# A change to a kernel

A Trainium2 kernel in Tile. Each change is traced through the code before it is run; then its result is given, and at the end why.

## The inputs

From the reference program:

~~~python
D_MODEL = 1024
BATCH = 1
SEQ = 1024
DEPTH = 2
N_A_LAYERS = DEPTH // 2
N_B_LAYERS = DEPTH - N_A_LAYERS
HG_HEADS = 8
HG_DIM = D_MODEL // HG_HEADS
HG_CHUNK = 32
SW_Q_HEADS = 16
SW_KV_HEADS = 4
SW_HEAD_DIM = D_MODEL // SW_Q_HEADS
SW_GROUP = SW_Q_HEADS // SW_KV_HEADS
SW_WINDOW = 128
REL_BUCKETS = 32
REL_MAX_DIST = 128
FFN_DIM = 2816
CONV_WIDTH = 3
ALPHA = (2.0 * DEPTH) ** 0.25
BETA = (8.0 * DEPTH) ** -0.25
LN_EPS = 1e-5
RMS_EPS = 1e-6
kernel_name = "yoco_hgrn2_swa_sink_convffn"
_drawn_inputs = setup_inputs
def setup_inputs(seed: int = 0) -> dict:
    key = jax.random.key(seed)
    ks = jax.random.split(key, 24)
    D, F = D_MODEL, FFN_DIM
    kv_dim = SW_KV_HEADS * SW_HEAD_DIM
    nrm = jax.random.normal
    x = nrm(ks[0], (BATCH, SEQ, D), jnp.float32)
    hgrn_w_in = nrm(ks[1], (N_A_LAYERS, D, 4 * D), jnp.float32) * D ** -0.5
    hgrn_w_in = hgrn_w_in.at[..., 2 * D:3 * D].multiply(BETA)
    hgrn_lb_logits = nrm(ks[2], (N_A_LAYERS + 1, D), jnp.float32) * 0.5
    hgrn_gnorm_w = 1.0 + 0.02 * nrm(ks[3], (N_A_LAYERS, HG_DIM), jnp.float32)
    hgrn_w_out = nrm(ks[4], (N_A_LAYERS, D, D), jnp.float32) * D ** -0.5 * BETA
    swa_w_q = nrm(ks[5], (N_B_LAYERS, D, D), jnp.float32) * D ** -0.5
    swa_sinks = nrm(ks[6], (N_B_LAYERS, SW_Q_HEADS), jnp.float32) * 0.5
    swa_w_out = nrm(ks[7], (N_B_LAYERS, D, D), jnp.float32) * D ** -0.5 * BETA
    shared_w_kv = nrm(ks[8], (D, 2 * kv_dim), jnp.float32) * D ** -0.5
    shared_w_kv = shared_w_kv.at[:, kv_dim:].multiply(BETA)
    rel_bias = nrm(ks[9], (REL_BUCKETS, SW_Q_HEADS), jnp.float32) * 0.5
    ffn_w_in = nrm(ks[10], (DEPTH, D, 2 * F), jnp.float32) * D ** -0.5 * BETA
    ffn_conv_w = nrm(ks[11], (DEPTH, CONV_WIDTH, 2 * F), jnp.float32) * CONV_WIDTH ** -0.5
    ffn_conv_b = nrm(ks[12], (DEPTH, 2 * F), jnp.float32) * 0.02
    ffn_w_out = nrm(ks[13], (DEPTH, F, D), jnp.float32) * F ** -0.5 * BETA
    ln_mix_g = 1.0 + 0.02 * nrm(ks[14], (DEPTH, D), jnp.float32)
    ln_mix_b = 0.02 * nrm(ks[15], (DEPTH, D), jnp.float32)
    ln_ffn_g = 1.0 + 0.02 * nrm(ks[16], (DEPTH, D), jnp.float32)
    ln_ffn_b = 0.02 * nrm(ks[17], (DEPTH, D), jnp.float32)
    return {"x": x, "hgrn_w_in": hgrn_w_in, "hgrn_lb_logits": hgrn_lb_logits,
            "hgrn_gnorm_w": hgrn_gnorm_w, "hgrn_w_out": hgrn_w_out,
            "swa_w_q": swa_w_q, "swa_sinks": swa_sinks, "swa_w_out": swa_w_out,
            "shared_w_kv": shared_w_kv, "rel_bias": rel_bias,
            "ffn_w_in": ffn_w_in, "ffn_conv_w": ffn_conv_w, "ffn_conv_b": ffn_conv_b,
            "ffn_w_out": ffn_w_out, "ln_mix_g": ln_mix_g, "ln_mix_b": ln_mix_b,
            "ln_ffn_g": ln_ffn_g, "ln_ffn_b": ln_ffn_b}
def setup_inputs(seed=0):
    import zlib
    import numpy as np
    out = dict(_drawn_inputs(seed))
    spreads = {}
    factors = {'hgrn_lb_logits': 4.483,
     'hgrn_gnorm_w': 25.717,
     'swa_sinks': 37.944,
     'rel_bias': 4.733,
     'ffn_conv_b': 8.0}
    for name, (base, spread) in spreads.items():
        noise = np.random.default_rng([zlib.crc32(name.encode()), seed]).standard_normal(out[name].shape)
        drawn = base * np.exp(spread * noise) if base else spread * noise
        out[name] = __import__('jax').numpy.asarray(drawn.astype(out[name].dtype))
    for name, factor in factors.items():
        out[name] = (out[name] * factor).astype(out[name].dtype)
    return out
~~~

## The kernel

This version passes the check below. Parts that the changes do not touch are left out, as marked.

~~~python
from contextlib import ExitStack, nullcontext
import numpy as np
import concourse.bass as bass
import concourse.tile as tile
from concourse import mybir
from concourse._compat import with_exitstack
from concourse.masks import make_identity
F32 = mybir.dt.float32
F32R = mybir.dt.float32r
U8 = mybir.dt.uint8
AF = mybir.ActivationFunctionType
ALU = mybir.AluOpType
P = 128
S = 1024
D = 1024
NB = S // P
KC = D // P
BL = 32
NH = 8
FF = 2816
NF = FF // P
ALPHA = float(4.0 ** 0.25)
LN_EPS = 1e-5
RMS_EPS = 1e-6
NEG = -3.0e38
BUCKETS = (list(range(16)) + [16] * 3 + [17] * 2 + [18] * 3 + [19] * 3 + [20] * 4 + [21] * 4
# ... lines 27 to 45 left out
class Order:
    def __init__(self):
        self.t = 0.0
        self.chains = []
    def spawn(self, gen, delay=0.0):
        task = [self.t + delay, gen]
        self.chains.append(task)
        return task
    def step(self, task):
        try:
            wait = next(task[1])
            task[0] = self.t + wait
        except StopIteration:
            task[1] = None
            self.chains.remove(task)
    def tick(self):
        for task in sorted(self.chains, key=lambda k: k[0]):
            if task[0] <= self.t:
                self.step(task)
    def finish(self, tasks):
        for task in tasks:
            while task[1] is not None:
                self.step(task)
@with_exitstack
def trunk(ctx: ExitStack, tc: tile.TileContext, a: dict, out: bass.AP):
    nc = tc.nc
    PS = bass.MemoryType.PSUM
    od = Order()
    EN = mybir.EngineType
    cp = ctx.enter_context(tc.tile_pool(name="cp", bufs=1))
    sm = ctx.enter_context(tc.tile_pool(name="sm", bufs=2))
    mmp = ctx.enter_context(tc.tile_pool(name="mmp", bufs=4, space=PS))
    axp = ctx.enter_context(tc.tile_pool(name="axp", bufs=2, space=PS))
    drp = ctx.enter_context(tc.tile_pool(name="drp", bufs=1, space=bass.MemoryType.DRAM))
    T = cp.tile([P, 2, KC, S], F32R, name="T")
    Y = cp.tile([P, 8, D], F32, name="Y")
    HL = cp.tile([P, 12, 1024], F32R, name="HL")
    ident = cp.tile([P, P], F32, name="ident")
    nhalf = cp.tile([P, 1], F32, name="nhalf")
    par = cp.tile([P, 81], F32, name="par")
    cwt = cp.tile([P, 2, 4, 2 * NF], F32, name="cwt")
    lbt = cp.tile([P, 2, NH], F32, name="lbt")
    msk = cp.tile([P, 7 * BL + P], U8, name="msk")
    h2d = drp.tile([P, 8, D], F32, name="h2d")
    ynd = drp.tile([P, 8, D], F32, name="ynd")
    gd = drp.tile([P, NF, S], F32, name="gd")
    rbd = drp.tile([16, P, 2 * P], F32, name="rbd")
    bsd = [drp.tile([P, FF // 256, 2, D], F32, name=f"bsd{l}") for l in range(2)]
    def psmm():
        return mmp.tile([P, 512], F32, name="psmm")
    def psax():
        return axp.tile([P, 1024], F32, name="psax")
    def urgent():
        return tc.high_priority(offset=300)
    ring = {"hl": 4, "raw": 0}
    tail, place = {}, {}
    def raw_tail(pool):
        tail["raw"] = [pool.tile([P, 1024], F32, name=f"raw{i}") for i in range(3)]
    def hl_at(i):
        return HL[:, 2 * i:2 * i + 2, :]
    def load(loads):
        raw = tail["raw"][ring["raw"] % 3]
        ring["raw"] += 1
        for view, src in loads(raw):
            nc.sync.dma_start(view, src)
        return raw
    def low_part(lo, src, hi, eng):
        make = lambda e: e.tensor_tensor(lo, src, hi.bitcast(F32), op=ALU.subtract)
        if isinstance(eng, list):
            eng.append(lambda: make(nc.vector))
        else:
            return make(eng or nc.vector)
    def split_into(hl, raw, eng=None):
        nc.scalar.copy(hl[:, 0], raw)
        low_part(hl[:, 1], raw, hl[:, 0], eng)
        return hl
    def split_raw(raw, eng=None):
        ring["hl"] += 1
        return split_into(hl_at((ring["hl"] - 1) % 6), raw, eng)
    def unit(loads, eng=None):
        return split_raw(load(loads), eng)
    def col_unit(w, c0, eng=None):
        wv = w.rearrange("(kc p) c -> p kc c", p=P)
        hl = unit(lambda r: [(r.rearrange("p (k c) -> p k c", k=KC), wv[:, :, c0:c0 + P])], eng)
        return hl.rearrange("p h (k c) -> p h k c", k=KC)
    def mm3(ps, st, mv, start, stop, n=512):
        nc.tensor.matmul(ps, st(0), mv(0), start=start, stop=False)
        nc.tensor.matmul(ps, st(0), mv(1), start=False, stop=False)
        nc.tensor.matmul(ps, st(1), mv(0), start=False, stop=stop)
        od.t += 3 * n / 2365.0
    def mm32(ps, lhsT, rhs, start=True, stop=True, cost=0.218, **kw):
        nc.tensor.matmul(ps, lhsT, rhs, start=start, stop=stop, **kw)
        od.t += cost
    def tr(ps, src):
        nc.tensor.transpose(ps, src, ident)
        od.t += 0.109
    def proj_T(hl, half, ps):
        for kc in range(KC):
            mm3(ps, lambda i: hl[:, i, kc, :], lambda i: T[:, i, kc, half * 512:(half + 1) * 512],
                kc == 0, kc == KC - 1)
            od.tick()
    def proj_tok(us, tp, ps):
        for i in range(2):
            for kc in range(KC):
                mm3(ps[:, i * 256:(i + 1) * 256], lambda j: T[:, j, kc, (2 * tp + i) * P:(2 * tp + i + 1) * P],
                    lambda j: us[kc // 4][:, j, kc % 4, :], kc == 0, kc == KC - 1, n=256)
                od.tick()
    def split(hi, lo, src, eng=None):
        nc.scalar.copy(hi, src)
        return low_part(lo, src, hi, eng)
    def split_scaled(hi, lo, src, scale):
        nc.scalar.activation(hi, src, AF.Copy, scale=scale)
        nc.vector.scalar_tensor_tensor(lo, src, scale, hi.bitcast(F32), op0=ALU.mult, op1=ALU.subtract)
    half_stats = {}
    def ln_half(tb, i):
        if tb not in half_stats:
            half_stats[tb] = sm.tile([P, 2, 6], F32, name="st", bufs=8)
        nc.vector.bn_stats(half_stats[tb][:, i, :], Y[:, tb, i * 512:(i + 1) * 512])
    def ln_stats(tb):
        st = half_stats.pop(tb)
        mv = sm.tile([P, 2], F32, name="mv")
        rs = sm.tile([P, 1], F32, name="rs")
        nc.vector.bn_aggr(mv, st)
        nc.vector.tensor_scalar(rs, mv[:, 1:2], 1.0, LN_EPS, op0=ALU.mult, op1=ALU.add)
        nc.gpsimd.tensor_tensor(rs, rs, nhalf, op=ALU.pow)
        return mv, rs
    def ln_normal(tb, on_scalar=False):
        y = Y[:, tb, :]
        mv, rs = ln_stats(tb)
        if on_scalar:
            ms = sm.tile([P, 1], F32, name="ms")
            nc.gpsimd.tensor_scalar(ms, mv[:, 0:1], -1.0, None, op0=ALU.mult)
            nc.gpsimd.tensor_tensor(ms, ms, rs, op=ALU.mult)
            nc.scalar.activation(y, y, AF.Identity, bias=ms, scale=rs)
            return
        for q in range(2):
            yq = y[:, q * 512:(q + 1) * 512]
            nc.vector.tensor_scalar(yq, yq, mv[:, 0:1], rs, op0=ALU.subtract, op1=ALU.mult)
# ... lines 184 to 196 left out
    def ln_mid(tb, gcol, bcol):
        ln_normal(tb)
        yield 11.0 if tb < 4 else 18.0
        hf = place["hf"](tb)
        for q in range(2):
            ln_turn(tb, hf, gcol, bcol, lambda _: psax()[:, :512], 2, (q,))
            if q == 0:
                yield 1.2
        ts = slice(tb * P, (tb + 1) * P)
        split(T[:, 0, :, ts], T[:, 1, :, ts], hf)
    def ln_rows(tbs, rows, wait, spill):
        for tb in tbs:
            for h in range(2):
                y = Y[:, tb, h * 512:(h + 1) * 512]
                for r, op in zip(rows, (ALU.mult, ALU.add)):
                    nc.vector.tensor_tensor(y, y, r[h], op=op)
                if h:
                    nc.sync.dma_start(spill[:, tb, :], Y[:, tb, :])
                yield wait
    def ln_last(tb, rows):
        y = Y[:, tb, :]
        mv, rs = ln_stats(tb)
        n = 1 if tb < NB - 1 else 2
        parts = [slice(h * D // n, (h + 1) * D // n) for h in range(n)]
        for hs in parts:
            nc.vector.scalar_tensor_tensor(y[:, hs], y[:, hs], mv[:, 0:1], rows[0][:, hs],
                                           op0=ALU.subtract, op1=ALU.mult)
        for hs in parts:
            nc.vector.scalar_tensor_tensor(y[:, hs], y[:, hs], rs, rows[1][:, hs], op0=ALU.mult, op1=ALU.add)
            nc.sync.dma_start(out[0, tb * P:(tb + 1) * P, hs], y[:, hs])
    def row_tiles(tiles, g, b):
        for r, v in zip(tiles, (g, b)):
            nc.sync.dma_start(r, bass.AP(tensor=v.tensor, offset=v.offset, ap=[[0, P], [1, D]]))
        return tiles
    def Y_to_T(h0, h1, t0, t1, eng=None):
        ts = slice(t0 * P, t1 * P)
        split(T[:, 0, h0:h1, ts], T[:, 1, h0:h1, ts], Y[:, h0:h1, ts], eng)
    def out_loads(rows, dh, kcs):
        return lambda r: [(r.rearrange("p (k c) -> p k c", c=512)[p0:p0 + n, i, :], src[:, dh * 512:(dh + 1) * 512])
                          for i, kc in enumerate(kcs) for p0, n, src in rows(kc)]
    def out_unit(rows, u, eng=None):
        hl = unit(out_loads(rows, 0, (2 * u, 2 * u + 1)), eng)
        return [hl[:, :, :512], hl[:, :, 512:]]
    def out_late(us, rows, u, TX):
        raw = load(out_loads(rows, 1, (2 * u, 2 * u + 1)))
        place = TX[:, u // 2].rearrange("p h k n -> p (h k n)")[:, u % 2 * 2048:(u % 2 + 1) * 2048]
        pair = place.rearrange("p (b h n) -> p h b n", b=2, h=2)
        split(pair[:, 0], pair[:, 1], raw.rearrange("p (b n) -> p b n", b=2))
        for b in range(2):
            us.append(place[:, b * 1024:(b + 1) * 1024].rearrange("p (h n) -> p h n", h=2))
    def out_part(ps, us, tb, kcs, first=0, last=KC - 1):
        for kc in kcs:
            mm3(ps, lambda j: T[:, j, kc, tb * P:(tb + 1) * P], lambda j: us[kc][:, j, :], kc == first, kc == last)
            od.tick()
# ... lines 251 to 254 left out
        for tb, ps in enumerate(begun):
# ... lines 256 to 281 left out
    def piece(j):
        t = HL[:, j, :] if j < 12 else tail["R"][:, j - 12, :]
        return t.rearrange("p (h n) -> p h n", h=2)
    class Up:
        def __init__(self, l, pool, rx):
            self.l, self.rx = l, rx
            self.wv = a["ffn_w_in"][l].rearrange("(kc p) c -> p kc c", p=P)
            self.TX = pool.tile([P, 3, 2, 4, 512], F32R, name="TX")
            self.W, self.raw, self.pieces = {}, {}, 0
# ... lines 291 to 319 left out
        def weights(self, fc):
            self.weight_load(fc)
            self.weight_sums(fc)
# ... lines 323 to 339 left out
        def weight_sums(self, fc):
            blocks, r1, r2 = self.raw.pop(fc)
            b11, b21, b12, b22 = r1[:, 0], r1[:, 1], r2[:, 0], r2[:, 1]
            ws = self.W[fc]
            split(ws[6][:, :512], ws[6][:, 512:], b22)
            tt(b11, b12, b11, op=sub)
            tt(b12, b22, b12, op=sub)
            tt(b22, b22, b11, op=sub)
            tt(b21, b21, b22, op=sub)
            split(blocks(1, 0), blocks(1, 1), r1)
            split(blocks(2, 0), blocks(2, 1), r2)
        def product(self, p, fc, ps):
            TX = self.TX
# ... lines 353 to 429 left out
    class Down:
        H = NF // 2
        ORDER = [1, 2, 5, 6, 7, 3, 4]
        def __init__(self, l, raw):
            self.last = l == 1
            self.w, self.sums, self.tasks, self.ahead = a["ffn_w_out"][l], bsd[l], [], []
            self.raw = list(raw)
        def begin(self, pool, banks):
            self.banks = banks
            self.R = pool.tile([P, 2, self.H, 512], F32, name="R")
            n = len(self.ahead) % 3
            self.raw = self.raw[:3 - n] + [pool.tile([P, 1024], F32, name="rd")] + self.raw[3 - n:]
        def block_a(self, dst, k, ar, ac):
            nc.sync.dma_start(dst, gd[:, ac * self.H + k, ar * 512:(ar + 1) * 512])
        def block_b(self, dst, k, br, bc):
            f0 = (br * self.H + k) * P
            nc.sync.dma_start(dst, self.w[f0:f0 + P, bc * 512:(bc + 1) * 512])
        def sum_b(self, dst, k, t):
            i, j = {1: (0, 0), 3: (0, 1), 4: (1, 0), 2: (1, 1)}[t]
            nc.sync.dma_start(dst, self.sums[:, k, i, j * 512:(j + 1) * 512])
        def operands(self, i, k):
            p = self.ORDER[i]
            R = self.R[:, :, k, :] if i > 1 else None
# ... lines 453 to 540 left out
            def shift(tb, r, op):
                if r is rows[0]:
                    nc.sync.dma_start(Y[:, tb, :], ynd[:, tb, :])
                tt(Y[:, tb, :], Y[:, tb, :], r, op=op)
# ... lines 545 to 554 left out
        def free_rows(self, j):
            return self.R[:, 0, 2 * j:2 * j + 2, :].rearrange("p a n -> p (a n)")
# ... lines 557 to 559 left out
    hgrn_pool = tc.tile_pool(name="hp", bufs=1, reuse_waits="tile")
    with tc.tile_pool(name="t", bufs=1, reuse_waits="tile") as raws, hgrn_pool as hp:
        raw_tail(raws)
        def ig_load(h, u):
            return load(lambda r: [(r.rearrange("p (k g c) -> p k g c", k=4, g=2)[:, :, g, :],
                                    w_iv[:, 4 * u:4 * u + 4, (2 + g) * D + h * P:(2 + g) * D + (h + 1) * P])
                                   for g in range(2)])
        def ig_split(raw, eng=None):
            return split_raw(raw, eng).rearrange("p h (k c) -> p h k c", k=4)
        def qf_load(h, g):
            c0 = g * D + h * P
            return load(lambda r: [(r.rearrange("p (k c) -> p k c", k=KC), w_iv[:, :, c0:c0 + P])])
        def qf_split(raw):
            return split_raw(raw).rearrange("p h (k c) -> p h k c", k=KC)
        VG = {}
        def ig_block(h, us, tp):
            if tp == 0:
                VG[h] = (hp.tile([P, NB, P], F32, name="V"), hp.tile([P, NB, P], F32, name="G"))
            V, G = VG[h]
            ps = psmm()
            proj_tok(us, tp, ps)
            pv = ps.rearrange("p (t g c) -> p t g c", t=2, g=2)
            ts = slice(2 * tp, 2 * tp + 2)
            nc.scalar.copy(V[:, ts, :], pv[:, :, 0, :])
            act = nc.scalar.activation(G[:, ts, :], pv[:, :, 1, :], AF.Sigmoid)
            return act, nc.vector.tensor_tensor(G[:, ts, :], G[:, ts, :], pv[:, :, 1, :], op=ALU.mult)
        nc.gpsimd.memset(nhalf, -0.5)
        make_identity(nc, ident)
        one = hp.tile([P, P], F32, name="one")
        nc.gpsimd.memset(one, 1.0)
        A = hp.tile([P, NB, P], F32, name="A")
        nc.gpsimd.memset(A, 0.0)
        Ab = hp.tile([P, NB, BL], F32, name="Ab")
        nc.gpsimd.memset(Ab, 0.0)
        with tc.tile_pool(name="ep", bufs=1, reuse_waits="tile") as ep:
            pr = ep.tile([81, P], F32, name="pr")
            def x_load(tb):
                nc.sync.dma_start(Y[:, tb, :], x[tb * P:(tb + 1) * P, :])
            def x_block(tb):
                ps = psax()
                for kc in range(KC):
                    tr(ps[:, kc * P:(kc + 1) * P], Y[:, tb, kc * P:(kc + 1) * P])
                ts = slice(tb * P, (tb + 1) * P)
                split(T[:, 0, :, ts], T[:, 1, :, ts], ps.rearrange("p (k t) -> p k t", k=KC))
            def x_pair(tb):
                yield 0.0
                x_block(tb)
                yield 0.5
                x_block(tb + 1)
            warm = sm.tile([P, 1], F32, name="warm")
            mf = hp.tile([P, 7 * BL + P], F32, name="kd")
            with tc.manual_schedule(engines={EN.PE, EN.SP, EN.Activation, EN.DVE}):
                for i, n in enumerate(("hgrn_lb_logits", "ln_mix_g", "ln_mix_b", "ln_ffn_g", "ln_ffn_b")):
                    nc.scalar.dma_start(pr[16 * i:16 * (i + 1), :], a[n].rearrange("r (k p) -> (r k) p", p=P))
                nc.scalar.dma_start(pr[80:81, :], a["hgrn_gnorm_w"])
# ... lines 615 to 634 left out
                nc.sync.dma_start(mf, a["masks"])
            for tp in range(1, NB // 2 - 1):
                ahead = od.spawn(x_pair(2 * tp + 2), 2.0)
                ig_block(0, us, tp)
                od.finish([ahead])
            nc.vector.tensor_copy(msk, mf)
# ... lines 641 to 643 left out
            lm = ep.tile([P, NH], F32, name="lm")
            le = ep.tile([P, 2, NH], F32, name="le")
# ... lines 646 to 654 left out
        def conv_params():
            yield 360.0
            for l in range(2):
                for k in range(2):
                    cr = hp.tile([88, P], F32, name="cr", bufs=2)
                    for j in range(2):
                        q = 2 * k + j
                        src = a["ffn_conv_w"][l, q] if q < 3 else a["ffn_conv_b"][l]
                        nc.scalar.dma_start(cr[44 * j:44 * (j + 1), :], src.rearrange("(c p) -> c p", p=P))
                    ps = psmm()
                    nc.tensor.transpose(ps[:, :88], cr, ident[:88, :88])
                    nc.vector.tensor_copy(cwt[:, l, 2 * k:2 * k + 2, :],
                                          ps[:, :88].rearrange("p (a b) -> p a b", a=2))
                    yield 0.0
            rb = hp.tile([32, 16], F32, name="rb")
            nc.scalar.dma_start(rb, a["rel_bias"])
            oh = hp.tile([32, 2 * P], F32, name="oh")
            nc.scalar.dma_start(oh, a["onehot"])
            yield 0.0
            ps = psmm()
            nc.tensor.matmul(ps[:16, :2 * P], rb, oh, start=True, stop=True)
            rl = hp.tile([16, 2 * P], F32, name="rl")
            nc.vector.tensor_copy(rl, ps[:16, :2 * P])
            nc.scalar.dma_start(rbd, rl.unsqueeze(1).to_broadcast([16, P, 2 * P]))
        params = od.spawn(conv_params())
        def qf(h, weights):
            qs = hp.tile([P, S], F32, name="qs")
            fg = hp.tile([P, S], F32, name="fg")
            kp = hp.tile([P, S], F32, name="kp")
            for half in range(2):
                ts = slice(half * 512, (half + 1) * 512)
                ps = psmm()
                proj_T(weights["f"], half, ps)
                nc.scalar.activation(fg[:, ts], ps, AF.Sigmoid)
                act = nc.scalar.activation(fg[:, ts], fg[:, ts], AF.Identity, bias=lbt[:, 0, h:h + 1],
                                           scale=lbt[:, 1, h:h + 1])
                nc.scalar.activation(kp[:, ts], fg[:, ts], AF.Identity, bias=one[:, 0:1], scale=-1.0)
                yield act, None
                ps = psmm()
                proj_T(weights["q"], half, ps)
                act = nc.scalar.activation(qs[:, ts], ps, AF.Sigmoid)
                yield act, nc.vector.tensor_tensor(qs[:, ts], qs[:, ts], ps, op=ALU.mult)
            weights["out"] = qs, fg, kp
        def recur(h, qs, fg, kp):
            qp = hp.tile([P, S], F32, name="qp")
            tot = hp.tile([P, S], F32, name="tot")
            def column_sums(ps, r, n):
                rv = r.rearrange("p (c b t) -> p c b t", b=P // BL, t=n)
                for b in range(P // BL):
                    mm32(ps[b * BL:(b + 1) * BL], one[:, :BL], rv[:, :, b, :], cost=ps.shape[1] / 2400.0,
                         tile_position=(0, b * BL))
            def place(dst, mi, src, view=lambda t: t):
                mask = view(msk[:, mi * BL:(mi + 1) * BL])
                return nc.vector.copy_predicated(dst, mask.unsqueeze(1).to_broadcast(list(dst.shape)), src)
            def scores(mi):
                ps = psax()
                pv = ps[:, :NB * BL].rearrange("p (c t) -> p c t", c=NB)
                for c in range(NB):
                    for b in range(P // BL):
                        o, bs = b * BL, slice(c * P + b * BL, c * P + (b + 1) * BL)
                        mm32(pv[o:o + BL, c, :], kp[:, bs], qp[:, bs], cost=0.03, tile_position=(0, o))
                return lambda: place(Ab, mi, pv)
            level = [fg, 0]
            def update(i):
                m = 1 << i
                nb = S // (2 * m)
                Tm, off = level
                qv = qp.rearrange("p (b u m) -> p b u m", u=2, m=m)
                kv = kp.rearrange("p (b u m) -> p b u m", u=2, m=m)
                tv = Tm[:, off:off + 2 * nb].rearrange("p (b u) -> p b u", u=2)
                nc.vector.tensor_tensor(qv[:, :, 1, :], qv[:, :, 1, :],
                                        tv[:, :, 0:1].to_broadcast([P, nb, m]), op=ALU.mult)
                (nc.gpsimd if i else nc.vector).tensor_tensor(kv[:, :, 0, :], kv[:, :, 0, :],
                                        tv[:, :, 1:2].to_broadcast([P, nb, m]), op=ALU.mult)
                noff = 0 if i == 0 else off + 2 * nb
                last = nc.vector.tensor_tensor(tot[:, noff:noff + nb], tv[:, :, 0], tv[:, :, 1], op=ALU.mult)
                level[:] = tot, noff
                return last
            yield 0.0
            r0 = hp.tile([P, S], F32, name="St")
            nc.vector.tensor_tensor(r0, qs, kp, op=ALU.mult)
            nc.vector.tensor_tensor(qp, qs, fg, op=ALU.mult)
            r1 = hp.tile([P, S // 2], F32, name="kd")
            nc.vector.tensor_tensor(r1, kp[:, 0::2], qp[:, 1::2], op=ALU.mult)
            update(0)
            r2 = hp.tile([P, 2, S // 4, 2], F32, name="og")
# ... lines 741 to 757 left out
            for i in range(2, 7):
# ... lines 759 to 761 left out
                else:
                    ps = psax()
                    pv = ps.rearrange("p (c t) -> p c t", c=NB)
                    for c in range(NB):
                        for b in range(P // (2 * m)):
                            t = c * P + 2 * m * b + m
                            for o in range(2 * m * b, 2 * m * b + m, BL):
                                mm32(ps[o:o + BL, t:t + m], kp[:, c * P + o:c * P + o + BL], qp[:, t:t + m],
                                     cost=0.03 * m / BL, tile_position=(0, o))
                    def put():
                        for b in range(P // (2 * m)):
                            o = 2 * m * b
                            nc.scalar.copy(A[o:o + m, :, o + m:o + 2 * m], pv[o:o + m, :, o + m:o + 2 * m])
                last = update(i)
                between(put() or last, 2)
                if i == 4:
                    for b in range(P // BL):
                        bs = slice(b * BL, (b + 1) * BL)
                        nc.scalar.copy(A[bs, :, bs], Ab[bs])
                yield 2.2
# ... lines 782 to 786 left out
            kd = hp.tile([P, S], F32, name="kd")
            nc.scalar.copy(kd, ps)
            yield 2.2
            V, G = VG[h]
# ... lines 791 to 794 left out
            St = hp.tile([P, NB, P], F32, name="St")
# ... lines 796 to 809 left out
            og = hp.tile([P, NB, P], F32, name="og")
            ss = sm.tile([P, NB], F32, name="ss")
            pv = ps.rearrange("p (c t) -> p c t", c=NB)
            for c in range(NB):
                nc.scalar.activation(og[:, c, :], pv[:, c, :], AF.Square, accum_out=ss[:, c:c + 1])
            nc.gpsimd.tensor_scalar(ss, ss, 1.0 / P, RMS_EPS, op0=ALU.mult, op1=ALU.add)
            nc.gpsimd.tensor_tensor(ss, ss, nhalf.to_broadcast([P, NB]), op=ALU.pow)
            nc.vector.tensor_tensor(og, pv, G, op=ALU.mult)
            between(nc.vector.tensor_tensor(og, og, ss.unsqueeze(2).to_broadcast([P, NB, P]), op=ALU.mult), 4)
            values_done[0] = h
            yield 8.0
            ps = psax()
            for c in range(NB):
                tr(ps[:, c * P:(c + 1) * P], og[:, c, :])
            if h < NH - 1:
                nc.scalar.activation(Y[:, h, :], ps, AF.Copy, scale=par[:, 80:81])
# ... lines 826 to 830 left out
        lead = [0, 3, 2, 2, 2, 2, 1, 1]
        begins = [4] + [8 * h + lead[h] for h in range(1, NH)]
        busy = {s for c in begins for s in (c - 1, c)}
        free, loads, sums, stores = {r: 0 for r in (0, 2, 4, 6)}, {}, {}, {}
        for i in range(2 * pairs):
            for s in range(8 * NH):
                for r in free:
                    at = next(n for n in range(s + 2, 9 * NH) if n not in busy and n not in sums)
                    if s not in loads and free[r] <= s and at + 1 <= begins[r] + 4:
                        break
# ... lines 841 to 843 left out
            loads[s], sums[at], stores[at + 1], free[r] = (i, r), (i, r), (i, r), at + 2
        slot_no = [-1]
        anchor, pending = {}, []
        def between(inst, n):
            with tc.issue_after(inst.ins):
                while pending and n:
                    pending.pop(0)()
                    n -= 1
        def slot_begin():
            slot_no[0] += 1
            n = slot_no[0]
            if n in stores:
                i, r = stores[n]
                nc.sync.dma_start(bsd[i // pairs][:, i % pairs, :, :], Y[:, r:r + 2, :])
            if n in loads:
                i, r = loads[n]
                for k in range(2):
                    row = (k * pairs + i % pairs) * P
                    nc.sync.dma_start(Y[:, r + k, :], a["ffn_w_out"][i // pairs][row:row + P, :])
            if n in sums:
                r = sums[n][1]
                blocks = Y[:, r:r + 2, :].rearrange("p a (b n) -> p a b n", b=2)
                (b11, b12), (b21, b22) = [(blocks[:, k, 0], blocks[:, k, 1]) for k in range(2)]
                for x, y, z in ((b11, b12, b11), (b12, b22, b12), (b22, b22, b11), (b21, b21, b22)):
                    pending.append(lambda x=x, y=y, z=z: tt(x, y, z, op=sub))
        def slot_end(act, dve, *makes):
            anchor["act"], anchor["dve"] = act, dve or anchor.get("dve", act)
            with tc.issue_after(anchor["act"].ins), tc.issue_after(anchor["dve"].ins):
                for make in makes:
                    make()
                while pending:
                    pending.pop(0)()
# ... lines 876 to 879 left out
        def out_split(raw):
            hl = split_raw(raw)
            out_us.extend([hl[:, :, :512], hl[:, :, 512:]])
        with tc.manual_schedule(engines={EN.PE, EN.SP}):
            w = {g: qf_split(raw) for g, raw in (("f", rawf), ("q", rawq))}
            nw, nraw = {}, {g: qf_load(1, k) for k, g in ((1, "f"), (0, "q"))}
            make_w = [lambda g=g: nw.update({g: qf_split(nraw[g])}) for g in "fq"]
            steps = qf(0, w)
            for k in range(4):
                slot_begin()
                slot_end(*next(steps), *(make_w[k - 1:k] if k else ()))
            for _ in steps:
                pass
            task = od.spawn(recur(0, *w["out"]))
            w = nw
            for h in range(1, NH):
                us, nw = [], {}
                raws = [ig_load(h, u) for u in range(2)]
                make_ig = [lambda u=u: us.append(ig_split(raws[u])) for u in range(2)]
                steps = qf(h, w)
                for make in ((), make_ig[:1], make_ig[1:], ()):
                    slot_begin()
                    slot_end(*next(steps), *make)
                for _ in steps:
                    pass
                if h < NH - 1:
# ... lines 906 to 910 left out
                for tp in range(NB // 2):
# ... lines 912 to 915 left out
                    slot_end(*ig_block(h, us, tp), *(make_w[tp - 1:tp] if tp else ()))
# ... lines 917 to 922 left out
        us = out_us
# ... lines 924 to 929 left out
        ps = psax()
# ... lines 931 to 934 left out
    def ffn(l, begun, us, rows, resid, gcol, bcol, end_rows, ln):
        with tc.tile_pool(name=f"t{l}", bufs=1, reuse_waits="tile") as pool:
            tail["R"] = pool.tile([P, 3, 1024], F32R, name="HT")
            tail["raw"] = [pool.tile([P, 1024], F32, name=f"rx{i}") for i in range(3)]
            down = Down(l, tail["raw"])
            with tc.tile_pool(name=f"u{l}", bufs=1, reuse_waits="tile") as pu:
# ... lines 941 to 943 left out
            with tc.tile_pool(name=f"d{l}", bufs=1, reuse_waits="tile") as pd:
# ... lines 945 to 947 left out
    def ln_next(tb, down):
        return ln_mid(tb, 48, 64)
    lns = ffn(0, begun, us, rows1, lambda tb: x[tb * P:(tb + 1) * P, :], 16, 32, None, ln_next)
    with (tc.tile_pool(name="ta", bufs=1, reuse_waits="tile") as raws,
          tc.tile_pool(name="at", bufs=1, reuse_waits="tile") as at):
        raw_tail(raws)
        Kh = at.tile([P, 2, 2, S], F32R, name="Kh")
        tri = at.tile([P, 2, P], F32, name="tri")
        nc.scalar.dma_start(tri, a["tri"])
        sk = at.tile([P, 16], F32, name="sk")
        nc.scalar.dma_start(sk, bass.AP(tensor=a["swa_sinks"].tensor, offset=0, ap=[[0, P], [1, 16]]))
        place["hf"] = lambda tb: at.tile([P, KC, P], F32, name="q", bufs=3)
        rows = []
        for v in (a["ln_ffn_g"][0], a["ln_ffn_b"][0]):
            rows.append([at.tile([P, 512], F32, name="X", bufs=4) for _ in range(2)])
# ... lines 963 to 967 left out
        Kl = at.tile([P, 2, S], F32R, name="Kl")
        Vt = at.tile([P, NB, 256], F32, name="Vt")
# ... lines 970 to 978 left out
        def k_part(half):
            ts = slice(half * 512, (half + 1) * 512)
            for c in range(2):
                ps = psmm()
                proj_T(khl[c], half, ps)
                heads = [(slice(64 * e, 64 * e + 64), slice(64 - 64 * e, 128 - 64 * e)) for e in range(2)]
                for e, (es, os) in enumerate(heads):
                    nc.scalar.copy(Kh[es, c, e, ts], ps[es])
                    nc.scalar.copy(Kh[os, c, e, ts], ps[es])
                for e, (es, os) in enumerate(heads):
                    nc.vector.tensor_tensor(Kl[es, c, ts], ps[es], Kh[es, c, e, ts].bitcast(F32), op=ALU.subtract)
        nsk = at.tile([P, 16], F32, name="nsk")
        nc.gpsimd.tensor_scalar(nsk, sk, -1.0, None, op0=ALU.mult)
        def v_part(tp):
            ps = psmm()
            proj_tok(uv, tp, ps)
            nc.scalar.copy(Vt[:, 2 * tp:2 * tp + 2, :], ps.rearrange("p (a b) -> p a b", a=2))
        wq = a["swa_w_q"][0].rearrange("(kc p) (h e) -> p kc h e", p=P, e=64)
        W0 = at.tile([P, 2, 4, P], F32, name="W0")
        bfs = {}
        def bias_load(c):
            pp, r = divmod(c, 4)
            bfs[c] = at.tile([P, 2, P], F32, name="bf", bufs=3)
            nc.sync.dma_start(bfs[c], bass.AP(tensor=rbd.tensor, offset=rbd.offset + (8 * pp + r) * 2 * P * P + P - 1,
                                              ap=[[2 * P - 1, P], [8 * P * P, 2], [1, P]]))
        lows = []
        def q_unit(c):
            bias_load(c)
            pp, r = divmod(c, 4)
            ring["hl"] = (2, 3, 4, 5, 0, 1, 4, 5)[c]
            hl = unit(lambda t: [(t.rearrange("p (k g e) -> p k g e", k=KC, g=2)[:, :, g, :],
                                  wq[:, :, 8 * pp + 4 * g + r, :]) for g in range(2)], lows)
            return hl.rearrange("p h (k c) -> p h k c", k=KC)
        def q_proj(hl):
            qs, done = [], []
            yield qs, done
            for half in range(2):
                q = at.tile([P, 2, 512], F32R, name="q", bufs=3)
# ... lines 1017 to 1026 left out
        def q_split(q, ps):
            heads = [(slice(64 * e, 64 * e + 64), slice(64 - 64 * e, 128 - 64 * e)) for e in range(2)]
            for e, (es, os) in enumerate(heads):
                nc.scalar.activation(q[es, e, :], ps[es], AF.Copy, scale=0.125)
            for e, (es, os) in enumerate(heads):
                nc.vector.scalar_tensor_tensor(q[os, e, :], ps[es], 0.125, q[es, e, :].bitcast(F32),
                                               op0=ALU.mult, op1=ALU.subtract)
        def attend(c, bp, q):
            pp, r = divmod(c, 4)
            ps = psax()
            pv = ps.rearrange("p (e j s) -> p e j s", e=2, j=2)
            for jj in range(2):
                j = 2 * bp + jj
                lo = P if j == 0 else 0
                qs, ks = slice((j % 4) * P, (j % 4 + 1) * P), slice((j - 1) * P + lo, (j + 1) * P)
                for e in range(2):
                    nc.tensor.matmul(pv[:, e, jj, lo:], q[bp // 2][:, e, qs], Kh[:, pp, e, ks], start=True, stop=False)
                for e in range(2):
                    es = slice(64 * e, 64 * e + 64)
                    nc.tensor.matmul(pv[:, e, jj, lo:], q[bp // 2][es, e, qs], Kl[es, pp, ks], start=False, stop=True)
            X = at.tile([P, 2, 2, P], F32, name="X", bufs=4)
            nc.scalar.copy(X, pv[:, :, :, P:])
            yield
            j0 = 1 if bp == 0 else 0
# ... lines 1051 to 1059 left out
            nm = sm.tile([P, 2, 2], F32, name="nm")
            se = sm.tile([P, 2, 2], F32, name="se")
            dn = sm.tile([P, 2, 2], F32, name="dn")
# ... lines 1063 to 1081 left out
            W = W0 if bp % 2 else Y[:, NB - 1, :].rearrange("p (k g s) -> p k g s", k=2, g=4)
# ... lines 1083 to 1102 left out
        def rows2(k):
            pp, r = divmod(k, 4)
            return [(64 * e, 64, wo2[(8 * pp + 4 * e + r) * 64:(8 * pp + 4 * e + r + 1) * 64, :]) for e in range(2)]
# ... lines 1106 to 1125 left out
        def make_lows():
            while lows:
                lows.pop(0)()
        flight = []
        with tc.manual_schedule(engines={EN.PE, EN.Activation, EN.DVE, EN.Pool}):
# ... lines 1131 to 1151 left out
            nc.scalar.activation(sm.tile([P, 1], F32, name="warm"), nhalf, AF.Exp)
# ... lines 1153 to 1213 left out
    def ln_end(tb, down):
        ln_last(tb, [down.free_rows(j) for j in range(2)])
    ffn(1, begun, us, rows2, lambda tb: h2d[:, tb, :], 24, 40, (a["ln_ffn_g"][1], a["ln_ffn_b"][1]), ln_end)
_INS = ["x", "hgrn_w_in", "hgrn_lb_logits", "hgrn_gnorm_w", "hgrn_w_out", "swa_w_q", "swa_sinks", "swa_w_out",
        "shared_w_kv", "rel_bias", "ffn_w_in", "ffn_conv_w", "ffn_conv_b", "ffn_w_out",
        "ln_mix_g", "ln_mix_b", "ln_ffn_g", "ln_ffn_b"]
def build(arrays):
    import concourse.bacc as bacc
    nc = bacc.Bacc("TRN2", target_bir_lowering=False, num_devices=1, dynamic_dma_scratch_size=1024)
    aps = {n: nc.dram_tensor(f"in_{n}_dram", v.shape, mybir.dt.from_np(v.dtype), kind="ExternalInput").ap()
           for n, v in arrays.items()}
    out = nc.dram_tensor("out_0_dram", (1, S, D), F32, kind="ExternalOutput").ap()
    with tile.TileContext(nc) as tc, tc.manual_schedule(engines={mybir.EngineType.PE}):
        trunk(tc, aps, out)
    return nc
def kernel(**inputs):
    from concourse.bass_utils import run_bass_kernel_spmd
    arrays = {n: np.ascontiguousarray(inputs[n]) for n in _INS}
    arrays.update(constant_arrays())
    nc = build(arrays)
    r = run_bass_kernel_spmd(nc, [{f"in_{n}_dram": v for n, v in arrays.items()}], core_ids=[0])
    return r.results[0]["out_0_dram"]
~~~

## The check

Each version is built for the chip and then run in the instruction-level simulator with its race detector on. The run must end, and the outputs must be finite and agree with the reference within bounds. A version can fail by a data race, a semaphore race, a deadlock, NaN or inf, wrong values, a read of memory that it has not written, or a refusal by the build. The simulator fills memory that was never written with NaN and refuses most reads of bytes that still belong to an earlier tile. Tile gives a tile its slot at its first write; tiles of one tag take their slots in the order in which the code first writes them, while other ready work may be reordered; a deadlock over slots is found when the kernel is built. The race detector takes semaphore waits and drains, with what follows from them, as order. Queue order serves between TensorE's matmuls and transposes, except in the row-tile case below; on another engine it does not order a compute instruction's write after an earlier compute instruction's read, whatever the distance. It also counts as data races, when nothing orders them, two engines on one PSUM bank and 32-partition quadrant, reads included; two matmuls from different row tiles of one tiling mode into one bank and quadrant; and two Pool instructions in which different Q7 cores both read or both write the same 16 partitions, the cores being counted from each operand's start partition. A wait on an engine's compute instruction covers its earlier compute instructions. Most reads of SBUF or PSUM bytes last written under another tensor's name are refused, padding included.

## Change 1, to the kernel above

~~~diff
--- before.py
+++ after.py
@@ -574,15 +574,15 @@
         VG = {}
         def ig_block(h, us, tp):
             if tp == 0:
-                VG[h] = (hp.tile([P, NB, P], F32, name="V"), hp.tile([P, NB, P], F32, name="G"))
+                VG[h] = (hp.tile([P, NB, P], F32, name="V", bufs=2), hp.tile([P, NB, P], F32, name="G", bufs=2))
             V, G = VG[h]
             ps = psmm()
             proj_tok(us, tp, ps)
             pv = ps.rearrange("p (t g c) -> p t g c", t=2, g=2)
             ts = slice(2 * tp, 2 * tp + 2)
+            nc.scalar.activation(G[:, ts, :], pv[:, :, 1, :], AF.Sigmoid)
             nc.scalar.copy(V[:, ts, :], pv[:, :, 0, :])
-            act = nc.scalar.activation(G[:, ts, :], pv[:, :, 1, :], AF.Sigmoid)
-            return act, nc.vector.tensor_tensor(G[:, ts, :], G[:, ts, :], pv[:, :, 1, :], op=ALU.mult)
+            nc.vector.tensor_tensor(G[:, ts, :], G[:, ts, :], pv[:, :, 1, :], op=ALU.mult)
         nc.gpsimd.memset(nhalf, -0.5)
         make_identity(nc, ident)
         one = hp.tile([P, P], F32, name="one")
@@ -609,9 +609,6 @@
             warm = sm.tile([P, 1], F32, name="warm")
             mf = hp.tile([P, 7 * BL + P], F32, name="kd")
             with tc.manual_schedule(engines={EN.PE, EN.SP, EN.Activation, EN.DVE}):
-                for i, n in enumerate(("hgrn_lb_logits", "ln_mix_g", "ln_mix_b", "ln_ffn_g", "ln_ffn_b")):
-                    nc.scalar.dma_start(pr[16 * i:16 * (i + 1), :], a[n].rearrange("r (k p) -> (r k) p", p=P))
-                nc.scalar.dma_start(pr[80:81, :], a["hgrn_gnorm_w"])
                 nc.scalar.copy(warm, nhalf)
                 x_load(0)
                 raw0 = ig_load(0, 0)
@@ -632,6 +629,9 @@
                 for tb in range(6, NB):
                     x_load(tb)
                 rawq = qf_load(0, 0)
+                for i, n in enumerate(("hgrn_lb_logits", "ln_mix_g", "ln_mix_b", "ln_ffn_g", "ln_ffn_b")):
+                    nc.sync.dma_start(pr[16 * i:16 * (i + 1), :], a[n].rearrange("r (k p) -> (r k) p", p=P))
+                nc.sync.dma_start(pr[80:81, :], a["hgrn_gnorm_w"])
                 nc.sync.dma_start(mf, a["masks"])
             for tp in range(1, NB // 2 - 1):
                 ahead = od.spawn(x_pair(2 * tp + 2), 2.0)
@@ -655,45 +655,50 @@
         def conv_params():
             yield 360.0
             for l in range(2):
+                crs = []
                 for k in range(2):
-                    cr = hp.tile([88, P], F32, name="cr", bufs=2)
+                    crs.append(hp.tile([88, P], F32, name="cr", bufs=2))
                     for j in range(2):
                         q = 2 * k + j
                         src = a["ffn_conv_w"][l, q] if q < 3 else a["ffn_conv_b"][l]
-                        nc.scalar.dma_start(cr[44 * j:44 * (j + 1), :], src.rearrange("(c p) -> c p", p=P))
+                        nc.scalar.dma_start(crs[k][44 * j:44 * (j + 1), :], src.rearrange("(c p) -> c p", p=P))
+                yield 10.0
+                for k, cr in enumerate(crs):
                     ps = psmm()
                     nc.tensor.transpose(ps[:, :88], cr, ident[:88, :88])
                     nc.vector.tensor_copy(cwt[:, l, 2 * k:2 * k + 2, :],
                                           ps[:, :88].rearrange("p (a b) -> p a b", a=2))
-                    yield 0.0
+                    yield 3.0
             rb = hp.tile([32, 16], F32, name="rb")
             nc.scalar.dma_start(rb, a["rel_bias"])
             oh = hp.tile([32, 2 * P], F32, name="oh")
             nc.scalar.dma_start(oh, a["onehot"])
-            yield 0.0
+            yield 10.0
             ps = psmm()
             nc.tensor.matmul(ps[:16, :2 * P], rb, oh, start=True, stop=True)
             rl = hp.tile([16, 2 * P], F32, name="rl")
             nc.vector.tensor_copy(rl, ps[:16, :2 * P])
+            yield 3.0
             nc.scalar.dma_start(rbd, rl.unsqueeze(1).to_broadcast([16, P, 2 * P]))
         params = od.spawn(conv_params())
         def qf(h, weights):
             qs = hp.tile([P, S], F32, name="qs")
             fg = hp.tile([P, S], F32, name="fg")
-            kp = hp.tile([P, S], F32, name="kp")
+            kp = hp.tile([P, S], F32, name="kp", bufs=2)
             for half in range(2):
                 ts = slice(half * 512, (half + 1) * 512)
                 ps = psmm()
                 proj_T(weights["f"], half, ps)
                 nc.scalar.activation(fg[:, ts], ps, AF.Sigmoid)
-                act = nc.scalar.activation(fg[:, ts], fg[:, ts], AF.Identity, bias=lbt[:, 0, h:h + 1],
-                                           scale=lbt[:, 1, h:h + 1])
+                nc.scalar.activation(fg[:, ts], fg[:, ts], AF.Identity, bias=lbt[:, 0, h:h + 1],
+                                     scale=lbt[:, 1, h:h + 1])
                 nc.scalar.activation(kp[:, ts], fg[:, ts], AF.Identity, bias=one[:, 0:1], scale=-1.0)
-                yield act, None
+                yield
                 ps = psmm()
                 proj_T(weights["q"], half, ps)
-                act = nc.scalar.activation(qs[:, ts], ps, AF.Sigmoid)
-                yield act, nc.vector.tensor_tensor(qs[:, ts], qs[:, ts], ps, op=ALU.mult)
+                nc.scalar.activation(qs[:, ts], ps, AF.Sigmoid)
+                nc.vector.tensor_tensor(qs[:, ts], qs[:, ts], ps, op=ALU.mult)
+                yield
             weights["out"] = qs, fg, kp
         def recur(h, qs, fg, kp):
             qp = hp.tile([P, S], F32, name="qp")
@@ -705,7 +710,7 @@
                          tile_position=(0, b * BL))
             def place(dst, mi, src, view=lambda t: t):
                 mask = view(msk[:, mi * BL:(mi + 1) * BL])
-                return nc.vector.copy_predicated(dst, mask.unsqueeze(1).to_broadcast(list(dst.shape)), src)
+                nc.vector.copy_predicated(dst, mask.unsqueeze(1).to_broadcast(list(dst.shape)), src)
             def scores(mi):
                 ps = psax()
                 pv = ps[:, :NB * BL].rearrange("p (c t) -> p c t", c=NB)
@@ -727,9 +732,8 @@
                 (nc.gpsimd if i else nc.vector).tensor_tensor(kv[:, :, 0, :], kv[:, :, 0, :],
                                         tv[:, :, 1:2].to_broadcast([P, nb, m]), op=ALU.mult)
                 noff = 0 if i == 0 else off + 2 * nb
-                last = nc.vector.tensor_tensor(tot[:, noff:noff + nb], tv[:, :, 0], tv[:, :, 1], op=ALU.mult)
+                nc.vector.tensor_tensor(tot[:, noff:noff + nb], tv[:, :, 0], tv[:, :, 1], op=ALU.mult)
                 level[:] = tot, noff
-                return last
             yield 0.0
             r0 = hp.tile([P, S], F32, name="St")
             nc.vector.tensor_tensor(r0, qs, kp, op=ALU.mult)
@@ -772,8 +776,9 @@
                         for b in range(P // (2 * m)):
                             o = 2 * m * b
                             nc.scalar.copy(A[o:o + m, :, o + m:o + 2 * m], pv[o:o + m, :, o + m:o + 2 * m])
-                last = update(i)
-                between(put() or last, 2)
+                update(i)
+                put()
+                between(2)
                 if i == 4:
                     for b in range(P // BL):
                         bs = slice(b * BL, (b + 1) * BL)
@@ -815,9 +820,11 @@
             nc.gpsimd.tensor_scalar(ss, ss, 1.0 / P, RMS_EPS, op0=ALU.mult, op1=ALU.add)
             nc.gpsimd.tensor_tensor(ss, ss, nhalf.to_broadcast([P, NB]), op=ALU.pow)
             nc.vector.tensor_tensor(og, pv, G, op=ALU.mult)
-            between(nc.vector.tensor_tensor(og, og, ss.unsqueeze(2).to_broadcast([P, NB, P]), op=ALU.mult), 4)
             values_done[0] = h
-            yield 8.0
+            between(4)
+            yield 5.0
+            nc.vector.tensor_tensor(og, og, ss.unsqueeze(2).to_broadcast([P, NB, P]), op=ALU.mult)
+            yield 3.0
             ps = psax()
             for c in range(NB):
                 tr(ps[:, c * P:(c + 1) * P], og[:, c, :])
@@ -836,19 +843,18 @@
             for s in range(8 * NH):
                 for r in free:
                     at = next(n for n in range(s + 2, 9 * NH) if n not in busy and n not in sums)
-                    if s not in loads and free[r] <= s and at + 1 <= begins[r] + 4:
+                    if s not in loads and free[r] <= s and at + 2 <= begins[r] + 4:
                         break
                 else:
                     continue
                 break
-            loads[s], sums[at], stores[at + 1], free[r] = (i, r), (i, r), (i, r), at + 2
+            loads[s], sums[at], stores[at + 2], free[r] = (i, r), (i, r), (i, r), at + 3
         slot_no = [-1]
-        anchor, pending = {}, []
-        def between(inst, n):
-            with tc.issue_after(inst.ins):
-                while pending and n:
-                    pending.pop(0)()
-                    n -= 1
+        pending = []
+        def between(n):
+            while pending and n:
+                pending.pop(0)()
+                n -= 1
         def slot_begin():
             slot_no[0] += 1
             n = slot_no[0]
@@ -866,13 +872,10 @@
                 (b11, b12), (b21, b22) = [(blocks[:, k, 0], blocks[:, k, 1]) for k in range(2)]
                 for x, y, z in ((b11, b12, b11), (b12, b22, b12), (b22, b22, b11), (b21, b21, b22)):
                     pending.append(lambda x=x, y=y, z=z: tt(x, y, z, op=sub))
-        def slot_end(act, dve, *makes):
-            anchor["act"], anchor["dve"] = act, dve or anchor.get("dve", act)
-            with tc.issue_after(anchor["act"].ins), tc.issue_after(anchor["dve"].ins):
-                for make in makes:
-                    make()
-                while pending:
-                    pending.pop(0)()
+        def slot_end(*makes):
+            for make in makes:
+                make()
+            between(4)
         values_done = [-1]
         wo = a["hgrn_w_out"][0]
         rows1 = lambda k: [(0, P, wo[k * P:(k + 1) * P, :])]
@@ -880,14 +883,15 @@
         def out_split(raw):
             hl = split_raw(raw)
             out_us.extend([hl[:, :, :512], hl[:, :, 512:]])
-        with tc.manual_schedule(engines={EN.PE, EN.SP}):
+        with tc.manual_schedule(engines={EN.PE, EN.SP, EN.Activation, EN.DVE, EN.Pool}):
             w = {g: qf_split(raw) for g, raw in (("f", rawf), ("q", rawq))}
             nw, nraw = {}, {g: qf_load(1, k) for k, g in ((1, "f"), (0, "q"))}
             make_w = [lambda g=g: nw.update({g: qf_split(nraw[g])}) for g in "fq"]
             steps = qf(0, w)
             for k in range(4):
                 slot_begin()
-                slot_end(*next(steps), *(make_w[k - 1:k] if k else ()))
+                next(steps)
+                slot_end(*(make_w[k - 1:k] if k else ()))
             for _ in steps:
                 pass
             task = od.spawn(recur(0, *w["out"]))
@@ -899,7 +903,8 @@
                 steps = qf(h, w)
                 for make in ((), make_ig[:1], make_ig[1:], ()):
                     slot_begin()
-                    slot_end(*next(steps), *make)
+                    next(steps)
+                    slot_end(*make)
                 for _ in steps:
                     pass
                 if h < NH - 1:
@@ -913,7 +918,8 @@
                         od.finish([task])
                         task = od.spawn(recur(h, *w["out"]))
                     slot_begin()
-                    slot_end(*ig_block(h, us, tp), *(make_w[tp - 1:tp] if tp else ()))
+                    ig_block(h, us, tp)
+                    slot_end(*(make_w[tp - 1:tp] if tp else ()))
                 w = nw
         od.finish([params])
         for half in range(2):
@@ -1035,15 +1041,15 @@
             pp, r = divmod(c, 4)
             ps = psax()
             pv = ps.rearrange("p (e j s) -> p e j s", e=2, j=2)
-            for jj in range(2):
-                j = 2 * bp + jj
-                lo = P if j == 0 else 0
-                qs, ks = slice((j % 4) * P, (j % 4 + 1) * P), slice((j - 1) * P + lo, (j + 1) * P)
-                for e in range(2):
-                    nc.tensor.matmul(pv[:, e, jj, lo:], q[bp // 2][:, e, qs], Kh[:, pp, e, ks], start=True, stop=False)
-                for e in range(2):
-                    es = slice(64 * e, 64 * e + 64)
-                    nc.tensor.matmul(pv[:, e, jj, lo:], q[bp // 2][es, e, qs], Kl[es, pp, ks], start=False, stop=True)
+            for low in range(2):
+                for jj in range(2):
+                    j = 2 * bp + jj
+                    lo = P if j == 0 else 0
+                    qs, ks = slice((j % 4) * P, (j % 4 + 1) * P), slice((j - 1) * P + lo, (j + 1) * P)
+                    for e in range(2):
+                        es = slice(64 * e, 64 * e + 64) if low else slice(0, P)
+                        nc.tensor.matmul(pv[:, e, jj, lo:], q[bp // 2][es, e, qs],
+                                         Kl[es, pp, ks] if low else Kh[:, pp, e, ks], start=not low and jj == 0, stop=bool(low) and jj == 1)
             X = at.tile([P, 2, 2, P], F32, name="X", bufs=4)
             nc.scalar.copy(X, pv[:, :, :, P:])
             yield
~~~

### Trace

1. The hunks in order.
 - `ig_block`: V and G get `bufs=2`; the sigmoid precedes the copy; no return value.
 - Startup: the `pr` loads move from the ACT queue to SP, after `rawq`.
 - `conv_params`: both `cr` loads precede the transposes; the waits are longer.
 - `qf`: kp gets `bufs=2`; bare yields.
 - `place`, `update`: no return values.
 - `recur`: `between(2)` and `between(4)`; the `og * ss` product moves behind `yield 5.0`.
 - Slot planner: deadline `at + 2`, `stores[at + 2]`, `free[r] = at + 3`.
 - `between`, `slot_end`: no `issue_after`; `slot_end` drains at most 4.
 - hgrn section: ACT, DVE and Pool become manual.
 - `attend`: low products follow all high ones, with new start/stop flags.

2. SBUF growth is 3 × 4096 = 12288 bytes. cp: 65536 + 32768 + 49152 + 512 + 32 + 352 + 1408 + 64 + 352 = 150176. raws: 12288. hp in the new version: one 512, A 4096, Ab 1024, kd 4096, V 8192, G 8192, cr 1024, rb 64, oh 1024, rl 1024, qs and fg 8192, kp 8192, qp and tot 8192, St 4096, og 4096, which is 62016. sm is about 1024 and ep 608. The total is 226112. With 224 KiB active and `dynamic_dma_scratch_size=1024`, about 228,200 remain if that scratch is per partition. The printed tiles fit, with about 2,100 bytes over.

3. Can the fully manual order deadlock on hp slots? qf(h) writes kp(h) while recur(h-1) still reads kp(h-1): two slots cover that. V and G at tp 0 are the same case. qs and fg keep one slot. The first `od.tick` takes recur to `yield 0.0`, and the second emits r0, qp, r1 and `update(0)`, after which `level` points at tot. Both ticks fall inside the 8 of `proj_T`, before fg(h) is written. The printed lines show no cycle; lines 741 to 757 are left out.

4. `pr` on SP: each DMA writes its own rows (16i to 16i+15, then row 80), before any reader in code order. `warm` and `mf` are unaffected. In `conv_params`, two `cr` tiles are live with `bufs=2`; layer 1's pair reuses them after layer 0's transposes. Row ranges 0:44 and 44:88 fill each. This closes.

5. `qf` yields four times and four `next(steps)` calls match; the closing `for` sets `weights["out"]`. `og * ss` still comes before the transposes in code, both on og of the same recur, and ss has two slots. This is a data dependence that Tile tracks.

6. `attend` flags. `ps` is 1024 fp32, two banks, and e picks the bank. In bank e the high jj=0 matmul has start=True, which clears the bank's bits. The high jj=1 matmul has start=False over clear bits and overwrites columns 256 to 511. The low ones then add. For bp=0, jj=0, columns 0 to 127 stay unwritten, and the printed copy reads only `P:`. As the Trainium skill's PSUM page puts it, one `first_mm` on the first matmul in the bank with disjoint columns is a working idiom, and `last_mm` has no effect. The low row tiles, 0 and 64, write different banks. No fault appears here.

7. `pending`: `slot_begin` adds at most 4 and `slot_end` removes up to 4, so nothing is left over. The sum is issued by the end of slot `at`, the store in `at + 2`, and a reload from `at + 3` on. Order is right for each placed task.

8. Are all tasks still placed? `bsd` has FF // 256 = 11 entries per layer and is indexed by `i % pairs`, so pairs = 11 and there are 22 tasks. begins = [4, 11, 18, 26, 34, 42, 49, 57]. Busy is {3,4,10,11,17,18,25,26,33,34,41,42,48,49,56,57}. Deadlines `begins[r] + 4`: r0 8, r2 22, r4 38, r6 53.

9. Baseline by hand, as (load slot, r, at): (0,0,2), (1,2,5), (2,4,6), (3,6,7), (7,2,9), (8,4,12), (9,6,13), (11,2,14), (14,4,16), (15,6,19), (16,2,20), (18,4,21), (21,6,23), (23,4,27), (25,6,28), (29,4,31), (30,6,32), (33,4,35), (34,6,36), (38,6,40), (42,6,44), (46,6,50). The last has 51 <= 53. That is exactly 22, which confirms the reading of pairs, and the plan had no room beyond it in this greedy order.

10. New rules:
 - i=0: (0,0,2), free 5. i=1: (1,2,5), free 8. i=2: (2,4,6), free 9. i=3: (3,6,7), free 10.
 - i=4: at s=5, r0 would give at=8, and 10 <= 8 fails. Then (8,2,12), free 15.
 - i=5: (9,4,13), free 16. i=6: (10,6,14), free 17.
 - i=7: (15,2,19), 21 <= 22, free 22. i=8: (16,4,20), free 23. i=9: (17,6,21), free 24.
 - i=10: r2 at s=22 gives 26 <= 22, no; (23,4,27), free 30. i=11: (24,6,28), free 31.
 - i=12: (30,4,32), 34 <= 38, free 35. i=13: (31,6,35), free 38.
 - i=14: r4 at s=35 gives 39 <= 38, no; (38,6,40), free 43.
 - i=15: (43,6,45), free 48. i=16: (48,6,50), 52 <= 53, free 53.
 - i=17: s=53 gives at=55, and 57 <= 53 fails. No later s succeeds on any r.

11. What does the search do then? No slot is found, so every s takes `else: continue` and the loop runs out with s=63, r=6 and the last `at`, 65. The following line still stores `loads[63] = (17, 6)`, `sums[65]`, `stores[67]`. For i = 18 to 21, `at` becomes 66, 67, 68, 69 and `loads[63]` is overwritten each time. `next` finds a value below 72 each time, so no exception stops the build.

12. Do those slots run? The printed `slot_begin` calls are 4 for head 0 and 4 + 4 for each of heads 1 to 7: slots 0 to 59. That fits begins[7] = 57 lying in the last tp loop. Even 64 slots would reach neither store 67 nor 68 to 71. So tasks 17 to 21 are never stored: `bsd[1][:, 6:11]`.

13. Who reads these? `Down(1)` takes `self.sums = bsd[1]`, and `sum_b` loads `self.sums[:, k, i, ...]` with H = NF // 2 = 11. Which k reach it is in the partly left-out `operands` and `run`, but the down product contracts over all 11 blocks. Step 9 shows the passing plan stored all 22, so no other writer was needed, and none is printed. The load therefore reads DRAM bytes never written; in the simulator those are NaN.

14. Weighing: the slots, flags and order hold on the printed lines. The planner overflow is certain on every schedule, since it is plain Python at build time. It should be met when the second FFN's down projection loads block 6 or later of `bsd[1]`: a read of unwritten memory, ahead of any NaN in the output.

Verdict before the run: it reads memory that it has not written, or goes out of bounds (chance of passing: 4 in 100).

### Result

The version produced NaN or inf.

~~~text
NonfiniteError: bsd1_85 has 65536 nan elements, 100%
~~~

## Trying a fix

Steps 10 to 13 found this. `bsd1_85` is `bsd[1]`, and 65536 is one 128 by 512 `sum_b` load, wholly unwritten. All 22 tasks need slots. Setting `free[r]` to `at + 2` suffices, since `slot_begin` stores before it loads; the later store and its deadline stay.

~~~diff
--- before.py
+++ after.py
@@ -849,5 +849,5 @@
                     continue
                 break
-            loads[s], sums[at], stores[at + 2], free[r] = (i, r), (i, r), (i, r), at + 3
+            loads[s], sums[at], stores[at + 2], free[r] = (i, r), (i, r), (i, r), at + 2
         slot_no = [-1]
         pending = []
~~~

Redone by hand, the search gives exactly the 22 loads and sums of step 9, the last at (46, r6, 50) with 52 <= 53. Every store comes one slot later; the tightest, r2 in slot 22, meets its deadline of 22 exactly. A reload may share the store's slot, behind it in code, so Tile orders it. Space is unchanged. The remaining risk is that exact deadline, or a fault that the NaN hid. Chance of passing: 85 in 100.

The patched version passed the check.

The run confirms that a plan with all 22 tasks leaves no NaN; the patched version was not run on a chip. The patch cures the fault. It gives up one part of change 1, the extra slot before a region is reloaded, so a reload may share a slot with the store; the later store and its deadline remain. Taking all three planner edits back to `at + 1` and `at + 2` would also place 22.

## Why change 1 failed

The deciding rule is in the code: every block read back needs a store that executes, and `slot_begin` runs for slots 0 to 59. The search books a task even when it ends without a `break`. Before the change, the `at + 1` deadline with the `at + 2` hold placed exactly 22, so that path was never taken.

A chip would be harmed too: the code never stores those weights, so leftover DRAM bytes would enter the down product (not run). NaN is only the simulator's fill.

The trace in hindsight. The forecast of a failure and its cause was right; the check reported it as NaN in `bsd1`, not as a refused read of unwritten memory, which step 14 and the verdict had named. Steps 10 to 12 decided it, and the passing run of the patched version bears them out.

Step 3 is false beyond head 0: "Both ticks fall inside the 8 of `proj_T`". From head 1 on, `recur(h)` is spawned in the `tp` loop just before `ig_block`, so its first ticks come in `proj_tok`, still before the next `qf`.

Step 13 rested on the left-out `operands` and `run` for which blocks are read; the result settles that unwritten ones are. Step 3's slot order leaned on left-out `recur` lines; the passing run shows no deadlock there.

To carry over. When a change tightens a deadline or lengthens a hold in a greedy build-time planner, rerun the plan by hand to the last task. Check what the code books when the search ends without a `break`, and whether that slot ever executes.
